# A change to a kernel

A Trainium2 kernel in raw Bass. Each change is traced through the code before it is run; then its result is given, and at the end why.

## The inputs

From the reference program:

~~~python
D_MODEL = 2048
BATCH = 1
SEQ = 256
DEPTH = 1
CONV_CH = 1024
CONV_K = 31
N_HEADS = 8
QK_NOPE = 128
QK_ROPE = 64
V_HEAD = 128
QK_HEAD = QK_NOPE + QK_ROPE
Q_LORA = 768
KV_LORA = 512
ATTN_CH = N_HEADS * V_HEAD
MIX_WIDTH = CONV_CH + ATTN_CH
IN_COLS = 2 * CONV_CH + Q_LORA + KV_LORA + QK_ROPE
ROPE_THETA = 10000.0
Q_BLOCK = 128
D_FF = ((8 * D_MODEL // 3 + 255) // 256) * 256
EPS = 1e-6
POOL_WIDTH = D_MODEL // 2
POOL_WINDOWS = (2, 4, 8, 16)
POOL_GROUP = POOL_WIDTH // len(POOL_WINDOWS)
LRU_WIDTH = D_MODEL // 2
LRU_HEADS = 8
LRU_HEAD_DIM = LRU_WIDTH // LRU_HEADS
CONV_WIDTH = 4
LRU_C = 8.0
MIX_WIDTH_2 = POOL_WIDTH + LRU_WIDTH
IN_PROJ_WIDTH = POOL_WIDTH + 2 * LRU_WIDTH
PEER_HEADS = 8
PEER_N_KEYS = 128
PEER_N_EXPERTS = PEER_N_KEYS * PEER_N_KEYS
PEER_D_KEY = 256
PEER_HALF = PEER_D_KEY // 2
PEER_TOPK = 16
PEER_CHUNK = 128
_drawn_inputs = setup_inputs
def setup_inputs(seed=0):
    out = dict(first_inputs(seed))
    for name, value in second_inputs(seed + 1).items():
        if name != "x":
            out[name + "_2"] = value
    return out
def setup_inputs(seed=0):
    import zlib
    import numpy as np
    out = dict(_drawn_inputs(seed))
    spreads = {}
    factors = {'conv_ln_b': 3.154,
     'norm1_g_2': 3.928,
     'pool_b_2': 7.617,
     'pool_scale_2': 18.987,
     'conv_b_2': 12.506,
     'gate_a_b_2': 64.0,
     'gate_x_b_2': 50.406,
     'norm2_g_2': 30.272,
     'norm_f_g_2': 7.851}
    for name, (base, spread) in spreads.items():
        noise = np.random.default_rng([zlib.crc32(name.encode()), seed]).standard_normal(out[name].shape)
        drawn = base * np.exp(spread * noise) if base else spread * noise
        out[name] = __import__('jax').numpy.asarray(drawn.astype(out[name].dtype))
    for name, factor in factors.items():
        out[name] = (out[name] * factor).astype(out[name].dtype)
    return out
~~~

## The kernel

This version passes the check below. Parts that the changes do not touch are left out, as marked.

~~~python
from contextlib import ExitStack
import numpy as np
import concourse.bass as bass
from concourse import mybir
ALU = mybir.AluOpType
ACT = mybir.ActivationFunctionType
AX = mybir.AxisListType
F32 = mybir.dt.float32
F32R = mybir.dt.float32r
I32 = mybir.dt.int32
U32 = mybir.dt.uint32
P = 128
S = 256
TT = S // P
D = 2048
DT = D // P
CONV_CH = 1024
CT = CONV_CH // P
CONV_K = 31
HEADS = 8
NOPE, ROPE, VH = 128, 64, 128
QK = NOPE + ROPE
QLT = 768 // P
KVT = 512 // P
DFF = 5632
FT = DFF // P
EPS = 1e-6
# ... lines 28 to 36 left out
TOPK = 16
HSLOTS = TT * TOPK
# ... lines 39 to 44 left out
KU = 8
CG = 256
HCH = 16
CHUNKS = [(c, min(HCH, FT - c)) for c in range(0, FT, HCH)]
def unit_plan():
# ... lines 50 to 54 left out
    unit, piece, plain, free = {}, {}, {}, []
    n_piece = n_plain = 0
    for name, n, split in seq:
        unit[name], piece[name], plain[name] = len(free), n_piece, n_plain
        for _ in range(n):
# ... lines 60 to 62 left out
            else:
                n_plain += 1
# ... lines 65 to 71 stand in the diff
LATE = ("ffn", "n1", "n2")
SPLITS = {"in1": 0, "out1": 1, "ffn": 2, "in2": 3, "out2": 4}
# ... lines 74 to 81 left out
def param_columns():
    at, col = {}, 0
# ... lines 84 to 88 left out
def build(nc, A, out):
    PC, NPARAM = param_columns()
    n_param_dmas = sum(len(t) for t in PARAM_TILES)
    with ExitStack() as ctx:
        def sem(name):
            return ctx.enter_context(nc.semaphore(name))
# ... lines 95 to 101 left out
        def sb(name, region, start, shape, dt=F32):
            return nc.alloc_sbuf_tensor_at(name, shape, dt, offset=place[region] + 4 * start)
# ... lines 104 to 106 left out
        xhi = sb("xhi", "xhi", 0, [P, DT, S], F32R)
        xlo = sb("xlo", "xlo", 0, [P, DT, S], F32R)
        res = sb("res", "res", 0, [P, DT, S])
        tmp = sb("tmp", "tmp", 0, [P, DT, S])
        mix = sb("mix", "mix", 0, [P, DT, S])
        r_at = [0]
        def keep(name, shape, dt=F32):
            n = int(np.prod(shape[1:]))
            t = sb(name, "rest", r_at[0], shape, dt)
            r_at[0] += -(-n // 8) * 8
            assert r_at[0] <= 4736
            return t
        par = keep("par", [P, NPARAM])
        ident = keep("ident", [P, P])
        ones = keep("ones", [P, P])
        rotT = keep("rotT", [ROPE, ROPE])
        mask = keep("mask", [P, 3, P])
        meansq = keep("meansq", [P, S])
        invms = keep("invms", [P, S])
        rstd = keep("rstd", [P, S])
        small = keep("small", [P, 64])
        halfpi = keep("halfpi", [P, 1])
        iota16 = keep("iota16", [P, TOPK])
        dot_r = keep("dot_r", [P, DOTS])
        idx_r = keep("idx_r", [P, GR], I32)
        w_r = keep("w_r", [P, HSLOTS])
        gate = keep("gate", [P, SLOTS])
        expert = keep("expert", [P, SLOTS], I32)
        dots = keep("dots", [P, SLOTS])
        sq_sum = keep("sq_sum", [P, 2, S])
        sq_r = keep("sq_r", [P, 2, 2, S])
# ... lines 138 to 143 stand in the diff
        kv_lat = sb("kv_lat", "arena", 5872, [P, KVT, S])
        k_raw = sb("k_raw", "arena", 6896, [P, S])
# ... lines 146 to 176 left out
        row = [sb(f"row{n}", ("res", "xlo")[n // 2], n % 2 * D, [P, D]) for n in range(GR)]
# ... lines 178 to 188 left out
        cposf = sb("cposf", "xhi", 3904, [P, 2, TT, TOPK])
        gain_f = sb("gain_f", "raw", 0, [P, D])
# ... lines 191 to 197 stand in the diff
        w_hi = sem("w_hi")
        w_lo = sem("w_lo")
        piece_used = sem("piece_used")
        plain_used = sem("plain_used")
        x_hi = sem("x_hi")
        x_lo = sem("x_lo")
        const_ready = sem("const_ready")
# ... lines 205 to 210 stand in the diff
        norm_sum = sem("norm_sum")
        norm_inv = sem("norm_inv")
        norm_rstd = sem("norm_rstd")
        norm_out = sem("norm_out")
        in1_ready = sem("in1_ready")
        u_ready = sem("u_ready")
        conv_step = sem("conv_step")
        mean_sum = sem("mean_sum")
        centred = sem("centred")
# ... lines 220 to 222 left out
        freq_done = sem("freq_done")
        trig_arg = sem("trig_arg")
# ... lines 225 to 229 left out
        s_max = sem("s_max")
        exp_ready = sem("exp_ready")
        prob_ready = sem("prob_ready")
        pT_done = sem("pT_done")
# ... lines 234 to 240 stand in the diff
        z_scaled = sem("z_scaled")
        z_hi = sem("z_hi")
# ... lines 243 to 247 left out
        res1_ready = sem("res1_ready")
# ... lines 249 to 253 left out
        res2_ready = sem("res2_ready")
# ... lines 255 to 298 left out
        def tiles_before(n):
            return sum(k for m, k in NORMS[:n] if m not in LATE)
        def two_tiles(a, g, i=None):
            return a[:, 2 * g:2 * g + 2, :] if i is None else a[:, bass.ds(i * 4 + 2 * g, 2), :]
        def col(name, t=0, n=1):
            return par[:, PC[name] + t:PC[name] + t + n]
# ... lines 305 to 312 left out
        IN1_COLS = [c for j in range(4) for c in (j * CG, CONV_CH + j * CG)] + [2 * CONV_CH + j * CG for j in range(5)]
        IN2_COLS = [CONV_CH + j * CG for j in range(4)] + [j * CG for j in range(4)] + [2 * CONV_CH + j * CG for j in range(4)]
        block = ctx.enter_context(nc.Block())
# ... lines 316 to 322 stand in the diff
                split, count = FREE[unit - RING]
                s = w_lo if split else plain_used
                if i is None:
                    sp.wait_ge(s, count)
                else:
                    sp.wait_ge(s, i * step + (count - step))
            def split_unit(unit, src, k=KU):
                dst = raw[:, unit % RING, 0:k * CG].rearrange("p (k c) -> p k c", k=k)
                sp.dma_start(dst, src).then_inc(slot_full[unit % RING], 16)
            def block_of(w, k0, k, cols, c=CG):
                return w[0, k0 * P:(k0 + k) * P, cols:cols + c].rearrange("(k p) c -> p k c", p=P)
            def group(unit, w, cols):
                for half in range(2):
                    slot_free(unit + half)
                    split_unit(unit + half, block_of(w, half * KU, KU, cols))
            def groups(unit, n, parts):
# ... lines 339 to 343 left out
                with sp.Fori(1, n) as i:
                    for j, (w, cols, step, k0, k) in enumerate(parts):
                        for half in range(2):
                            u = unit + 2 * j + half
# ... lines 348 to 355 stand in the diff
                    if name == "conv_w_lo":
                        src = A["conv_w"][0, 0:16, :]
                    elif name == "conv_w_hi":
                        src = A["conv_w"][0, 16:CONV_K, :]
                    else:
                        src = A[name][0]
                        if len(src.shape) == 1:
                            src = src.rearrange("(a n) -> a n", a=1)
# ... lines 364 to 369 stand in the diff
            u = UNIT0["kraw"]
            slot_free(u)
            c = 2 * CONV_CH + (QLT + KVT) * P
            sp.dma_start(plain(u, DT, ROPE), block_of(A["w_in"], 0, DT, c, ROPE)).then_inc(slot_full[u % RING], 16)
            for hd in range(HEADS):
                u = UNIT0["uq"] + hd
                slot_free(u)
                sp.dma_start(plain(u, QLT, QK), block_of(A["w_uq"], 0, QLT, hd * QK, QK)).then_inc(slot_full[u % RING], 16)
            for n in range(HEADS // 2):
# ... lines 379 to 381 left out
                sp.dma_start(plain(u, KVT, c), block_of(A["w_ukv"], 0, KVT, n * c, c)).then_inc(slot_full[u % RING], 16)
# ... lines 383 to 413 left out
        def _(pool):
            steps = [0]
            def link(ins):
                steps[0] += 1
                ins.then_inc(const_step, 1)
                pool.wait_ge(const_step, steps[0])
# ... lines 420 to 460 left out
            for n, table in enumerate(("peer_u_2", "peer_v_2")):
                with pool.Fori(0, PH) as hd:
                    for j in range(HSLOTS):
                        done = n * SLOTS + j
                        if n == 0 and j % TOPK == 0:
                            pool.wait_ge(sel_ready, hd * TT + (j // TOPK + 1))
# ... lines 467 to 474 left out
                                                     bass.IndirectOffsetOnAxis(ap=idx_r[:, j % GR:j % GR + 1], axis=0))\
                            .then_inc(row_full[j % GR], 16)
# ... lines 477 to 499 stand in the diff
                    pe.wait_ge(norm_inv, n)
                for t in range(tiles):
                    if t % 4 == 0:
                        pe.wait_ge(norm_sq, sq_count(n, t // 4))
                    last = mm(pnorm, ones[:], sq[:, t, :], start=(t == 0), stop=(t == tiles - 1))
                last.then_inc(norm_sum, 1)
            def wide_total(name):
                n = NI[name]
                pe.wait_ge(norm_inv, n)
# ... lines 509 to 515 stand in the diff
                    for f in range(2):
                        n = piece + 2 * half + f
# ... lines 518 to 523 stand in the diff
                        for t in range(k):
                            last = mm(banks[f][:, 0:S], wlo[:, n % 4, t, :], xh[:, half * k + t, :], start=False,
                                      stop=(half == 1 and t == k - 1))
                        last.then_inc(piece_used, 1)
            PAIRS = (pl[0:2], pl[2:4])
            def layer(piece, turns, ready, done=0, first=0, **k):
                with pe.Fori(first, turns) as i:
                    for j in range(2):
                        pe.wait_ge(ready, i * 2 + (done + j + 1))
# ... lines 533 to 542 stand in the diff
            pe.wait_ge(slot_full[u % RING], landed(u))
            pe.wait_ge(in1_ready, 14)
# ... lines 545 to 549 left out
            pe.wait_ge(norm_out, tiles_before(NI["q"] + 1))
            pe.wait_ge(in1_ready, 16)
            for hd in range(HEADS):
# ... lines 553 to 558 left out
                for t in range(QLT):
                    mm(pl[n][:, at:at + S], w[:, t, 0:NOPE], q_lat[:, t, :], start=(t == 0), stop=(t == QLT - 1))
# ... lines 561 to 566 stand in the diff
                u = UNIT0["ukv"] + n
# ... lines 568 to 574 left out
                for tt in range(TT):
                    for t in range(KVT):
# ... lines 577 to 591 stand in the diff
                    pe.wait_ge(s_ready, hd - 1)
                for qt, at, n in ((0, 0, P), (1, P, S)):
                    q = slice(qt * P, (qt + 1) * P)
                    mm(pl[hd % 2][:, at:at + n], q_nope[:, hd, q], k_nope[:, hd, 0:n], start=True, stop=False)
                    last = mm(pl[hd % 2][:, at:at + n], q_pe[0:ROPE, hd, q], k_pe[0:ROPE, 0:n], start=False, stop=True)
                last.then_inc(s_done, 1)
# ... lines 598 to 608 stand in the diff
                    pe.wait_ge(pT_ready, hd - 1)
# ... lines 610 to 615 stand in the diff
                v = slice(hd * VH, (hd + 1) * VH)
# ... lines 617 to 627 stand in the diff
                    k = pairs + 1
# ... lines 629 to 636 stand in the diff
                        pe.wait_ge(down_ready, 2 + 8 * c)
                    group(PIECE0[f"gu{c}"] + 4, PAIRS[1], i=i, step=8)
# ... lines 639 to 643 left out
                pe.wait_ge(gate_scaled, pairs + 1)
# ... lines 645 to 654 stand in the diff
            for n in range(2):
# ... lines 656 to 709 left out
            for n in range(PH):
# ... lines 711 to 715 left out
                if n == 0:
# ... lines 717 to 719 left out
                    for m in range(8):
                        t, f4 = m // 4, m % 4
# ... lines 722 to 729 left out
        def _(act):
            activation = nc.scalar.activation
            def copy(o, i):
                return nc.scalar.activation(o, i, ACT.Copy)
            def four(bank):
                return bank[:].rearrange("p (a b) -> p a b", a=4)
            def two(bank):
                return bank[:].rearrange("p (a b) -> p a b", a=2)
            def norm_squares(n, src, sq):
                tiles = NORMS[n][1]
                for t in range(0, tiles, 4):
                    e = min(t + 4, tiles)
                    activation(sq[:, t:e, :], src[:, t:e, :], ACT.Square).then_inc(norm_sq, 1)
            def norm_root(n):
                act.wait_ge(norm_inv, n + 1)
                if n:
                    act.wait_ge(norm_out, tiles_before(n))
                activation(rstd[:], invms[:], ACT.Sqrt).then_inc(norm_rstd, 1)
            def weights_hi(unit, piece, k=KU, i=None, step=0):
                for half in range(2):
                    u = unit + half
                    act.wait_ge(slot_full[u % RING], landed(u) if i is None else i * (2 * step) + landed(u))
                    w = raw[:, u % RING, 0:k * CG].rearrange("p (k f c) -> p k f c", k=k, f=2)
                    for f in range(2):
                        n = piece + 2 * half + f
# ... lines 755 to 784 stand in the diff
                a, b = PAIRS[g % 2]
# ... lines 786 to 797 left out
                activation(dst[:, 1, :], b[:, 0:S], fn).then_inc(in1_ready, 1)
            PAIRS = (pl[0:2], pl[2:4])
# ... lines 800 to 805 stand in the diff
            act.wait_ge(in1_ready, 15)
            norm_squares(NI["q"], q_lat, tmp)
# ... lines 808 to 810 left out
            for n in range(HEADS // 2):
                act.wait_ge(plain_used, PLAIN0["uq"] + 2 * n + 2)
# ... lines 813 to 832 stand in the diff
            act.wait_ge(conv_silu, CT)
            norm_squares(NI["conv"], mix, conv_a)
# ... lines 835 to 837 left out
            def exponentials(hd):
                b = hd % 2 * 512
                act.wait_ge(s_max, hd + 1)
# ... lines 841 to 843 left out
                activation(prob[:, b:b + P], score[:, b:b + P], ACT.Exp, bias=small[:, m:m + 1],
# ... lines 845 to 862 stand in the diff
            norm_root(NI["attn"])
            act.wait_ge(norm_out, tiles_before(NI["attn"] + 1))
            for t in range(0, DT, 4):
                copy(xhi[:, t:t + 4, :], mix[:, t:t + 4, :]).then_inc(x_hi, 1)
            def layer(name, turns, ready, dst, sq):
                u, n = UNIT0[name], PIECE0[name]
                act.sem_inc(ready, 2)
                def out(g, i=None):
                    act.wait_ge(piece_used, n + 4 * (g + 1) if i is None else i * 8 + (n + 4 * (g + 1)))
                    for a, fn, done in ((sq, ACT.Square, norm_sq), (dst, ACT.Copy, ready)):
                        for f in range(2):
                            t = 2 * g + f
                            d = a[:, t, :] if i is None else a[:, bass.ds(i * 4 + t, 1), :].rearrange("p a b -> p (a b)")
                            last = activation(d, PAIRS[g % 2][f][:, 0:S], fn)
                        last.then_inc(done, 1)
                weights_hi(u + 2, n + 4)
                out(0)
                with act.Fori(1, turns) as i:
                    weights_hi(u, n, i=i, step=8)
                    out(-1, i)
                    weights_hi(u + 2, n + 4, i=i, step=8)
                    out(0, i)
                out(2 * turns - 1)
# ... lines 886 to 892 stand in the diff
                def gate_out(i=None):
                    act.wait_ge(gate_scaled, pairs + 2 if i is None else i + (pairs + 2))
                    activation(silu[:], silu[:], ACT.Silu).then_inc(silu_ready, 1)
                def hidden_hi(at, i=None):
                    act.wait_ge(mul_ready, pairs + at + 2 if i is None else i + (pairs + at + 2))
                    d = hhi[:, 2 * at:2 * at + 2, :] if i is None else hhi[:, bass.ds(i * 2 + 2 * at, 2), :]
                    copy(d, hid[:]).then_inc(hid_hi, 1)
# ... lines 900 to 911 left out
                def down_squares(g, i=None):
                    if c + 1 < len(CHUNKS):
                        return
                    act.wait_ge(down_ready, 3 + 8 * c + g if i is None else i * 2 + (3 + 8 * c + g))
                    activation(two_tiles(mix, g, i), two_tiles(tmp, g, i), ACT.Square).then_inc(norm_sq, 1)
# ... lines 917 to 924 left out
                after = f"gu{c + 1}" if c + 1 < len(CHUNKS) else "in2a"
# ... lines 926 to 932 stand in the diff
                name, j = ("in2a", g) if g < 8 else ("in2b", g - 8)
# ... lines 934 to 942 left out
            act.wait_ge(x_lo, 4 * (SPLITS["in2"] + 1))
# ... lines 944 to 1029 left out
        def _(dve):
            V = nc.vector
            steps = [0]
            def link(ins):
                steps[0] += 1
                ins.then_inc(dve_step, 1)
                dve.wait_ge(dve_step, steps[0])
# ... lines 1037 to 1043 left out
            def norm_finish(n, src, gain, dst, d):
                norm_scale(n, d)
                for t in range(NORMS[n][1]):
                    V.scalar_tensor_tensor(dst[:, t, :], src[:, t, :], col(gain, t), rstd[:], ALU.mult, ALU.mult)\
                        .then_inc(norm_out, 1)
            def weights_lo(unit, piece, k=KU, i=None, step=0, between=None):
                for half in range(2):
                    u = unit + half
                    w = raw[:, u % RING, 0:k * CG].rearrange("p (k f c) -> p k f c", k=k, f=2)
                    for f in range(2):
                        n = piece + 2 * half + f
                        dve.wait_ge(w_hi, n + 1 if i is None else i * step + (n + 1))
                        V.tensor_tensor(wlo[:, n % 4, 0:k, :], w[:, :, f, :], whi[:, n % 4, 0:k, :].bitcast(F32), ALU.subtract)\
                            .then_inc(w_lo, 1)
                        if between:
                            between()
            def input_lo(name, src):
                for t in range(0, DT, 4):
                    dve.wait_ge(x_hi, 4 * SPLITS[name] + t // 4 + 1)
                    V.tensor_tensor(xlo[:, t:t + 4, :], src[:, t:t + 4, :], xhi[:, t:t + 4, :].bitcast(F32), ALU.subtract)\
                        .then_inc(x_lo, 1)
            TURN = 2 * np.pi
            T1 = 6.28125
            T2 = float(np.float32(np.round((TURN - T1) * 2.0 ** 21) / 2.0 ** 21))
            T3 = float(np.float32(TURN - T1 - T2))
            MAGIC = 1.5 * 2.0 ** 23
# ... lines 1070 to 1090 stand in the diff
            def add_taps(n):
                for k, c in taps[n_taps[0]:n_taps[0] + n]:
# ... lines 1093 to 1095 left out
                    else:
                        dve.wait_ge(conv_step, n_taps[0] - 1)
                        ins = V.scalar_tensor_tensor(conv_a[:, c, :], u, conv_tap(k, c), conv_a[:, c, :], ALU.mult, ALU.add)
                    ins.then_inc(conv_step, 1)
                    n_taps[0] += 1
            for g in range(1, len(IN1_COLS)):
                weights_lo(UNIT0["in1"] + 2 * g, PIECE0["in1"] + 4 * g, between=lambda: add_taps(4))
                if g % 2 == 0 and g <= 8:
                    j = g // 2 - 1
                    dve.wait_ge(in1_ready, 2 + g)
                    V.tensor_tensor(conv_u[:, 2 * j:2 * j + 2, CPAD:], conv_a[:, 2 * j:2 * j + 2, :], sig[:, j % 2], ALU.mult)\
# ... lines 1107 to 1112 stand in the diff
            dve.wait_ge(mean_sum, 1)
            link(V.tensor_scalar(mean_b[:], pg[2][:, 0:S], 1.0 / CONV_CH, None, ALU.mult))
            for c in range(CT):
                V.tensor_tensor(conv_a[:, c, :], conv_a[:, c, :], mean_b[:], ALU.subtract).then_inc(centred, 1)
            dve.wait_ge(centred, CT)
# ... lines 1118 to 1132 left out
            dve.wait_ge(const_ready, 7)
            def head_scores(hd):
                b = hd % 2 * 512
                m = 40 + hd % 2 * 4
                dve.wait_ge(s_done, hd + 1)
                if hd >= 2:
                    dve.wait_ge(exp_ready, 2 * (hd - 1))
                V.scalar_tensor_tensor(score[:, b:b + 3 * P], pl[hd % 2][:, 0:3 * P], SCALE,
                                       mask[:].rearrange("p a b -> p (a b)"), ALU.mult, ALU.add).then_inc(s_ready, 1)
                dve.wait_ge(s_ready, hd + 1)
                V.tensor_reduce(small[:, 48:49], score[:, b:b + P], AX.X, ALU.max)
# ... lines 1144 to 1155 stand in the diff
                dve.wait_ge(exp_ready, 2 * hd + 2)
                link(V.reciprocal(small[:, r:r + 2], small[:, m:m + 2]))
# ... lines 1158 to 1163 stand in the diff
            def layer(name, turns):
                u, n = UNIT0[name], PIECE0[name]
                weights_lo(u + 2, n + 4)
# ... lines 1167 to 1192 stand in the diff
            both = rstd[:].unsqueeze(1).broadcast_to([P, 2, S])
            pairs = 0
            for c, (t0, n) in enumerate(CHUNKS):
                u, pc = UNIT0[f"gu{c}"], PIECE0[f"gu{c}"]
                def scale_gates(i=None):
                    k = pairs + 1
                    dve.wait_ge(piece_used, pc + 4 if i is None else i * 8 + (pc + 4))
                    dve.wait_ge(mul_ready, k if i is None else i + k)
# ... lines 1201 to 1237 left out
                def down_out(g, i=None):
                    dve.wait_ge(piece_used, pd + 4 * (g + 1) if i is None else i * 8 + (pd + 4 * (g + 1)))
                    for f in range(2):
                        t = 2 * g + f
                        d = tmp[:, t, :] if i is None else tmp[:, bass.ds(i * 4 + t, 1), :].rearrange("p a b -> p (a b)")
                        bank = pl[2 * (g % 2) + f][:, 0:S]
# ... lines 1244 to 1252 left out
                pairs += n // 2
                if c + 1 < len(CHUNKS):
# ... lines 1255 to 1262 stand in the diff
            V.memset(l_x[:, :, 0:LPAD], 0.0)
            for g, w in enumerate(POOL_WINDOWS):
# ... lines 1265 to 1271 left out
            def in2_out(g):
                dve.wait_ge(piece_used, PIECE0["in2a"] + 4 * (g + 1))
# ... lines 1274 to 1298 left out
            def short_conv(c):
                dve.wait_ge(in2_ready, 2 + c // 2 + 1)
                for k in range(LCONV):
                    src, wk = l_x[:, c, k:k + S], col("conv_w_2", k * 8 + c)
# ... lines 1303 to 1310 left out
            def pool_group(g):
                w = POOL_WINDOWS[g]
                dve.wait_ge(in2_ready, 2 + 4 + g + 1)
                for f in (2 * g, 2 * g + 1):
                    cur, other, step = p_u[:, f, :], win[:], 1
# ... lines 1316 to 1532 left out
~~~

## The check

Each version is built for the chip and then run in the instruction-level simulator with its race detector on. The run must end, and the outputs must be finite and agree with the reference within bounds. A version can fail by a data race, a semaphore race, a deadlock, NaN or inf, wrong values, a read of memory that it has not written, or a refusal by the build. The simulator fills memory that was never written with NaN and refuses most reads of bytes that still belong to an earlier tile.

## Change 1, to the kernel above

~~~diff
--- before.py
+++ after.py
@@ -65,7 +65,7 @@
                 free.append((False, n_plain))
     return unit, piece, plain, free
 UNIT0, PIECE0, PLAIN0, FREE = unit_plan()
-NORMS = (("pre", 16), ("q", QLT), ("kv", KVT), ("ln", CT), ("conv", CT), ("attn", 8), ("post", 16),
+NORMS = (("q", QLT), ("kv", KVT), ("ln", CT), ("conv", CT), ("attn", 8), ("post", 16),
          ("ffn", 16), ("postf", 16), ("n1", 16), ("n2", 16))
 NI = {name: n for n, (name, _) in enumerate(NORMS)}
 WIDE = ("post", "ffn", "postf", "n1", "n2")
@@ -138,6 +138,8 @@
         CPAD = CONV_K - 1
         prow = sb("prow", "tmp", 0, [P, len(PARAM_TILES), P])
         xin = sb("xin", "mix", 0, [P, TT, D])
+        xn = sb("xn", "arena", 0, [P, TT, D])
+        xsq = sb("xsq", "xlo", 0, [P, TT, D])
         conv_a = sb("conv_a", "arena", 0, [P, CT, S])
         conv_u = sb("conv_u", "arena", 2048, [P, CT, CPAD + S])
         q_lat = sb("q_lat", "arena", 4336, [P, QLT, S])
@@ -191,7 +193,7 @@
         pl = [ctx.enter_context(nc.psum_tensor(f"pl{n}", [P, 512], F32)) for n in range(4)]
         pg = [ctx.enter_context(nc.psum_tensor(f"pg{n}", [P, 512], F32)) for n in range(4)]
         pnorm = pg[3][:, 0:S]
-        x_in = sem("x_in")
+        x_in = [sem(f"x_in{t}") for t in range(TT)]
         par_in = sem("par_in")
         pos_in = sem("pos_in")
         slot_full = [sem(f"slot_full{n}") for n in range(RING)]
@@ -205,6 +207,12 @@
         par_T = sem("par_T")
         par_ready = sem("par_ready")
         x_T = sem("x_T")
+        x_sq = sem("x_sq")
+        x_inv = sem("x_inv")
+        x_rstd = sem("x_rstd")
+        x_norm = sem("x_norm")
+        xn_T = sem("xn_T")
+        xn_ready = sem("xn_ready")
         res_ready = sem("res_ready")
         norm_sq = sem("norm_sq")
         sq_added = sem("sq_added")
@@ -234,7 +242,6 @@
         pT_ready = sem("pT_ready")
         o_done = sem("o_done")
         o_ready = sem("o_ready")
-        x_scaled = sem("x_scaled")
         gate_scaled = sem("gate_scaled")
         silu_scaled = sem("silu_scaled")
         gelu_ready = sem("gelu_ready")
@@ -316,7 +323,7 @@
         @block.sync
         def _(sp):
             for t in range(TT):
-                sp.dma_start(xin[:, t, :], A["x"][0, t * P:(t + 1) * P, :]).then_inc(x_in, 16)
+                sp.dma_start(xin[:, t, :], A["x"][0, t * P:(t + 1) * P, :]).then_inc(x_in[t], 16)
             def slot_free(unit, i=None, step=0):
                 if unit < RING:
                     return
@@ -348,8 +355,6 @@
                             slot_free(u + RING, i, 8)
                             src = w[0, (k0 + half * k) * P:(k0 + (half + 1) * k) * P, bass.ds(i * step + cols, CG)]
                             split_unit(u, src.rearrange("(k p) c -> p k c", p=P), k)
-            for n in range(2):
-                group(UNIT0["in1"] + 2 * n, A["w_in"], IN1_COLS[n])
             for t, tile in enumerate(PARAM_TILES):
                 r = 0
                 for name, rows in tile:
@@ -364,6 +369,8 @@
                     flat = src.rearrange("a n -> (a n)").rearrange("(r c) -> r c", c=P)
                     sp.dma_start(prow[r:r + rows, t, :], flat).then_inc(par_in, 16)
                     r += rows
+            for n in range(2):
+                group(UNIT0["in1"] + 2 * n, A["w_in"], IN1_COLS[n])
             sp.dma_start(angle[:].bitcast(I32), A["positions"].broadcast_to([P, S])).then_inc(pos_in, 16)
             for n in range(2, len(IN1_COLS)):
                 group(UNIT0["in1"] + 2 * n, A["w_in"], IN1_COLS[n])
@@ -477,23 +484,30 @@
         @block.tensor
         def _(pe):
             mm = nc.tensor.matmul
-            pe.wait_ge(const_ready, 4)
+            pe.wait_ge(const_ready, 2)
+            def x_tiles(src, t, f4, bank):
+                for f in range(4):
+                    c = (f4 * 4 + f) * P
+                    last = nc.tensor.transpose(bank[:, f * P:(f + 1) * P], src[:, t, c:c + P], ident[:])
+                return last
+            for n in range(8):
+                t, f4 = n // 4, n % 4
+                pe.wait_ge(x_in[t], 16)
+                if n >= 3:
+                    pe.wait_ge(res_ready, n - 2)
+                x_tiles(xin, t, f4, pg[n % 3]).then_inc(x_T, 1)
             pe.wait_ge(par_in, 16 * n_param_dmas)
             for t, tile in enumerate(PARAM_TILES):
                 rows = sum(r for _, r in tile)
                 c = PC[tile[0][0]]
                 last = nc.tensor.transpose(pl[0][:, c:c + rows], prow[0:rows, t, :], ident[0:rows, 0:rows])
             last.then_inc(par_T, 1)
-            mm(pl[1][0:ROPE, 0:1], small[0:1, 0:ROPE], ones[0:1, 0:1], start=True, stop=True).then_inc(freq_done, 1)
-            pe.wait_ge(x_in, 16 * TT)
-            banks = [pg[0], pg[1], pg[2], pl[2], pl[3], pg[0], pg[1], pg[2]]
-            for n, (t, f4) in enumerate((t, f4) for t in range(TT) for f4 in range(4)):
-                if n >= 5:
-                    pe.wait_ge(res_ready, n - 4)
-                for f in range(4):
-                    c = (f4 * 4 + f) * P
-                    last = nc.tensor.transpose(banks[n][:, f * P:(f + 1) * P], xin[:, t, c:c + P], ident[:])
-                last.then_inc(x_T, 1)
+            for n in range(8):
+                t, f4 = n // 4, n % 4
+                pe.wait_ge(x_norm, t + 1)
+                if n >= 3:
+                    pe.wait_ge(xn_ready, n - 2)
+                x_tiles(xn, t, f4, pl[1 + n % 3]).then_inc(xn_T, 1)
             def norm_total(n, sq):
                 tiles = NORMS[n][1]
                 if n:
@@ -509,7 +523,7 @@
                 pe.wait_ge(sq_added, 7 * (WIDE.index(name) + 1))
                 mm(pnorm, ones[:], sq_sum[:, 0, :], start=True, stop=False)
                 mm(pnorm, ones[:], sq_sum[:, 1, :], start=False, stop=True).then_inc(norm_sum, 1)
-            def group(piece, banks, xh=xhi, xl=xlo, k=KU, i=None, step=0, rest=None):
+            def group(piece, banks, xh=xhi, xl=xlo, k=KU, i=None, step=0, rest=None, arriving=None):
                 for half in range(2):
                     if half and rest:
                         pe.wait_ge(*rest)
@@ -518,6 +532,8 @@
                         pe.wait_ge(w_hi, n + 1 if i is None else i * step + (n + 1))
                         for t in range(k):
                             w, x = whi[:, n % 4, t, :], half * k + t
+                            if arriving and f == 0 and t % 4 == 0:
+                                pe.wait_ge(x_lo, 4 * SPLITS[arriving] + x // 4 + 1)
                             mm(banks[f][:, 0:S], w, xh[:, x, :], start=(half == 0 and t == 0), stop=False)
                             mm(banks[f][:, 0:S], w, xl[:, x, :], start=False, stop=False)
                         pe.wait_ge(w_lo, n + 1 if i is None else i * step + (n + 1))
@@ -533,10 +549,14 @@
                         group(piece + 4 * j, PAIRS[j], i=i, step=8, **k)
             def inputs(name):
                 pe.wait_ge(x_lo, 4 * (SPLITS[name] + 1))
-            norm_total(NI["pre"], tmp)
-            inputs("in1")
-            pe.wait_ge(par_ready, 2)
-            layer(PIECE0["in1"], 6, in1_ready)
+            pe.wait_ge(par_ready, 1)
+            pe.wait_ge(xn_ready, 8)
+            for j in range(2):
+                pe.wait_ge(in1_ready, j + 1)
+                group(PIECE0["in1"] + 4 * j, PAIRS[j], arriving="in1")
+            pe.wait_ge(const_ready, 4)
+            mm(pg[0][0:ROPE, 0:1], small[0:1, 0:ROPE], ones[0:1, 0:1], start=True, stop=True).then_inc(freq_done, 1)
+            layer(PIECE0["in1"], 6, in1_ready, first=1)
             pe.wait_ge(in1_ready, 13)
             group(PIECE0["in1"] + 48, PAIRS[0])
             u = UNIT0["kraw"]
@@ -561,6 +581,10 @@
                 for t in range(QLT):
                     last = mm(pg[n % 2][0:ROPE, at:at + S], w[:, t, NOPE:QK], q_lat[:, t, :], start=(t == 0), stop=(t == QLT - 1))
                 last.then_inc(plain_used, 1)
+            pe.wait_ge(conv_step, CONV_K * CT)
+            for t in range(CT):
+                last = mm(pg[2][:, 0:S], ones[:], conv_a[:, t, :], start=(t == 0), stop=(t == CT - 1))
+            last.then_inc(mean_sum, 1)
             pe.wait_ge(norm_out, tiles_before(NI["kv"] + 1))
             pe.wait_ge(q_ready, HEADS)
             for n in range(HEADS // 2):
@@ -577,15 +601,12 @@
                         last = mm(pg[tt][:, n % 2 * S:(n % 2 + 1) * S], kv_lat[:, t, tt * P:(tt + 1) * P],
                                   w[:, t, :, NOPE:NOPE + VH], start=(t == 0), stop=(t == KVT - 1))
                 last.then_inc(plain_used, 1)
+                if n == 1:
+                    norm_total(NI["ln"], tmp[:, 0:8, :])
             pe.wait_ge(kv_ready, 8)
             for n in range(4):
                 mm(pl[n][0:ROPE, :], rotT[:], q_pe[0:ROPE, 2 * n:2 * n + 2, :], start=True, stop=True)
             mm(pg[0][0:ROPE, 0:S], rotT[:], k_raw[0:ROPE, :], start=True, stop=True).then_inc(rot_done, 1)
-            pe.wait_ge(conv_step, CONV_K * CT)
-            for t in range(CT):
-                last = mm(pg[2][:, 0:S], ones[:], conv_a[:, t, :], start=(t == 0), stop=(t == CT - 1))
-            last.then_inc(mean_sum, 1)
-            norm_total(NI["ln"], tmp[:, 0:8, :])
             pe.wait_ge(roped, 1)
             def scores(hd):
                 if hd >= 2:
@@ -598,11 +619,8 @@
             prob = tmp[:, 8:12, :].rearrange("p a b -> p (a b)")
             probT = tmp[:, 12:16, :].rearrange("p a b -> p (a b)")
             scores(0)
+            scores(1)
             for hd in range(HEADS):
-                if hd + 1 < HEADS:
-                    scores(hd + 1)
-                if hd == 1:
-                    norm_total(NI["conv"], conv_a)
                 b = hd % 2 * 512
                 pe.wait_ge(prob_ready, hd + 1)
                 if hd >= 2:
@@ -610,6 +628,8 @@
                 for n in range(3):
                     last = nc.tensor.transpose(pl[2 + hd % 2][:, n * P:(n + 1) * P], prob[:, b + n * P:b + (n + 1) * P], ident[:])
                 last.then_inc(pT_done, 1)
+                if hd + 2 < HEADS:
+                    scores(hd + 2)
                 pe.wait_ge(pT_ready, hd + 1)
                 if hd >= 2:
                     pe.wait_ge(o_ready, hd - 1)
@@ -617,11 +637,12 @@
                 mm(pg[1 + hd % 2][:, 0:S], v_tok[:, 0, v], probT[:, b:b + S], start=True, stop=False, skip_group_check=True)
                 mm(pg[1 + hd % 2][:, P:S], v_tok[:, 1, v], probT[:, b + S:b + S + P], start=False, stop=True,
                    skip_group_check=True).then_inc(o_done, 1)
+                if hd == 1:
+                    norm_total(NI["conv"], conv_a)
             norm_total(NI["attn"], tmp)
             inputs("out1")
             layer(PIECE0["out1"], 4, out1_ready)
             wide_total("post")
-            inputs("ffn")
             pairs = 0
             for c, (t0, n) in enumerate(CHUNKS):
                 def gates_ups(i=None):
@@ -629,8 +650,9 @@
                     pe.wait_ge(gate_scaled, k if i is None else i + k)
                     if c:
                         pe.wait_ge(down_ready, 1 + 8 * c)
-                    group(PIECE0[f"gu{c}"], PAIRS[0], i=i, step=8)
-                    if c == 0 and i is None:
+                    first = c == 0 and i is None
+                    group(PIECE0[f"gu{c}"], PAIRS[0], i=i, step=8, arriving="ffn" if first else None)
+                    if first:
                         wide_total("ffn")
                     pe.wait_ge(mul_ready, k if i is None else i + k)
                     if c:
@@ -645,10 +667,9 @@
                 pe.wait_ge(hid_lo, pairs - n // 4 + 1)
                 layer(PIECE0[f"down{c}"], 4, down_ready, 8 * c, xh=hhi, xl=hlo, k=n // 2, rest=(hid_lo, pairs + 1))
             wide_total("postf")
-            inputs("in2")
             for j in range(2):
                 pe.wait_ge(in2_ready, j + 1)
-                group(PIECE0["in2a"] + 4 * j, PAIRS[j])
+                group(PIECE0["in2a"] + 4 * j, PAIRS[j], arriving="in2")
                 if j == 0:
                     wide_total("n1")
             layer(PIECE0["in2a"], 4, in2_ready, first=1)
@@ -755,30 +776,30 @@
                         if n >= 4:
                             act.wait_ge(piece_used, n - 3 if i is None else i * step + (n - 3))
                         copy(whi[:, n % 4, 0:k, :], w[:, :, f, :]).then_inc(w_hi, 1)
-            def input_hi(norm, scaled=None):
-                for t in range(0, DT, 4):
-                    if scaled is None:
-                        act.wait_ge(norm_out, tiles_before(NI[norm]) + t + 4)
-                    else:
-                        act.wait_ge(x_scaled, scaled + t + 4)
-                    copy(xhi[:, t:t + 4, :], mix[:, t:t + 4, :]).then_inc(x_hi, 1)
-                    if scaled is not None:
-                        for k in (t, t + 2):
-                            activation(tmp[:, k:k + 2, :], res[:, k:k + 2, :], ACT.Square).then_inc(norm_sq, 1)
+            def input_hi(ready, gain):
+                for t4 in range(0, DT, 4):
+                    act.wait_ge(ready, t4 // 4 + 1)
+                    for t in range(t4, t4 + 4):
+                        last = activation(xhi[:, t, :], res[:, t, :], ACT.Copy, scale=col(gain, t))
+                    last.then_inc(x_hi, 1)
+                    for t in (t4, t4 + 2):
+                        activation(tmp[:, t:t + 2, :], res[:, t:t + 2, :], ACT.Square).then_inc(norm_sq, 1)
+            for t in range(TT):
+                act.wait_ge(x_in[t], 16)
+                activation(xsq[:, t, :], xin[:, t, :], ACT.Square, accum_out=small[:, 48 + t:49 + t]).then_inc(x_sq, 1)
+                for f4 in range(4):
+                    n = 4 * t + f4
+                    act.wait_ge(x_T, n + 1)
+                    copy(res[:, f4 * 4:f4 * 4 + 4, t * P:(t + 1) * P], four(pg[n % 3])).then_inc(res_ready, 1)
+                    if f4 == 1:
+                        act.wait_ge(x_inv, t + 1)
+                        activation(small[:, 52 + t:53 + t], small[:, 50 + t:51 + t], ACT.Sqrt).then_inc(x_rstd, 1)
             act.wait_ge(par_T, 1)
             copy(par[:], pl[0][:, 0:NPARAM]).then_inc(par_ready, 1)
-            act.wait_ge(freq_done, 1)
-            copy(small[0:ROPE, 32:33], pl[1][0:ROPE, 0:1]).then_inc(par_ready, 1)
-            banks = [pg[0], pg[1], pg[2], pl[2], pl[3], pg[0], pg[1], pg[2]]
-            for n in range(8):
-                act.wait_ge(x_T, n + 1)
-                t, f4 = n // 4, n % 4
-                copy(res[:, f4 * 4:f4 * 4 + 4, t * P:(t + 1) * P], four(banks[n])).then_inc(res_ready, 1)
-            act.wait_ge(res_ready, 8)
-            norm_squares(NI["pre"], res, tmp)
             weights_hi(UNIT0["in1"], PIECE0["in1"])
-            norm_root(NI["pre"])
-            input_hi("pre")
+            for t in range(0, DT, 4):
+                act.wait_ge(xn_ready, 4 + t // 4 + 1)
+                copy(xhi[:, t:t + 4, :], mix[:, t:t + 4, :]).then_inc(x_hi, 1)
             act.sem_inc(in1_ready, 2)
             def in1_out(g):
                 act.wait_ge(piece_used, PIECE0["in1"] + 4 * (g + 1))
@@ -800,6 +821,9 @@
             for g in range(1, len(IN1_COLS)):
                 weights_hi(UNIT0["in1"] + 2 * g, PIECE0["in1"] + 4 * g)
                 in1_out(g - 1)
+                if g == 2:
+                    act.wait_ge(freq_done, 1)
+                    copy(small[0:ROPE, 32:33], pg[0][0:ROPE, 0:1]).then_inc(par_ready, 1)
             in1_out(len(IN1_COLS) - 1)
             act.wait_ge(plain_used, PLAIN0["kraw"] + 1)
             copy(k_raw[0:ROPE, :], pl[2][0:ROPE, 0:S]).then_inc(in1_ready, 1)
@@ -813,20 +837,21 @@
                 copy(q_nope[:, 2 * n:2 * n + 2, :], two(pl[n])).then_inc(q_ready, 1)
                 copy(q_pe[0:ROPE, 2 * n:2 * n + 2, :], pg[n % 2][0:ROPE, :].rearrange("p (a b) -> p a b", a=2))\
                     .then_inc(q_ready, 1)
+            act.wait_ge(centred, CT)
+            act.wait_ge(norm_sum, NI["kv"] + 1)
+            norm_squares(NI["ln"], conv_a, tmp)
             for n in range(HEADS // 2):
+                if n == 2:
+                    norm_root(NI["ln"])
                 act.wait_ge(plain_used, PLAIN0["ukv"] + n + 1)
                 copy(k_nope[:, 2 * n:2 * n + 2, :], two(pl[n])).then_inc(kv_ready, 1)
                 if n % 2:
                     for a in range(2):
                         copy(v_tok[:, a, n // 2 * 512:(n // 2 + 1) * 512], pg[a][:]).then_inc(kv_ready, 1)
-            act.wait_ge(centred, CT)
-            act.wait_ge(norm_sum, NI["kv"] + 1)
-            norm_squares(NI["ln"], conv_a, tmp)
             act.wait_ge(const_ready, 7)
             act.wait_ge(trig_arg, 2)
             activation(sinT[0:ROPE, :], sinT[0:ROPE, :], ACT.Sin).then_inc(trig_ready, 1)
             activation(cosT[0:ROPE, :], cosT[0:ROPE, :], ACT.Sin, bias=halfpi[0:ROPE, :], scale=-1.0).then_inc(trig_ready, 1)
-            norm_root(NI["ln"])
             act.wait_ge(norm_out, tiles_before(NI["ln"] + 1))
             for c in range(CT):
                 activation(mix[:, c, :], conv_a[:, c, :], ACT.Silu, bias=col("conv_ln_b", c)).then_inc(conv_silu, 1)
@@ -845,18 +870,22 @@
                            accum_out=small[:, m + 2:m + 3]).then_inc(exp_ready, 1)
                 activation(prob[:, b + P:b + 3 * P], score[:, b + P:b + 3 * P], ACT.Exp, bias=small[:, m + 1:m + 2],
                            accum_out=small[:, m + 3:m + 4]).then_inc(exp_ready, 1)
+            def outputs(hd):
+                act.wait_ge(o_done, hd + 1)
+                copy(mix[:, 8 + hd, :], pg[1 + hd % 2][:, 0:S]).then_inc(o_ready, 1)
             exponentials(0)
             for hd in range(HEADS):
                 if hd + 1 < HEADS:
                     exponentials(hd + 1)
-                if hd == 1:
-                    norm_root(NI["conv"])
                 act.wait_ge(pT_done, hd + 1)
                 if hd >= 2:
                     act.wait_ge(o_done, hd - 1)
                 copy(probT[:, hd % 2 * 512:hd % 2 * 512 + 3 * P], pl[2 + hd % 2][:, 0:3 * P]).then_inc(pT_ready, 1)
-                act.wait_ge(o_done, hd + 1)
-                copy(mix[:, 8 + hd, :], pg[1 + hd % 2][:, 0:S]).then_inc(o_ready, 1)
+                if hd:
+                    outputs(hd - 1)
+                if hd == 1:
+                    norm_root(NI["conv"])
+            outputs(HEADS - 1)
             act.wait_ge(o_ready, HEADS)
             norm_squares(NI["attn"], mix[:, 8:16, :], tmp)
             weights_hi(UNIT0["out1"], PIECE0["out1"])
@@ -886,7 +915,7 @@
             layer("out1", 4, out1_ready, tmp, mix)
             weights_hi(UNIT0["gu0"], PIECE0["gu0"])
             norm_root(NI["post"])
-            input_hi("ffn", 0)
+            input_hi(res1_ready, "pre_ffn_norm")
             pairs = 0
             for c, (t0, n) in enumerate(CHUNKS):
                 u, pc = UNIT0[f"gu{c}"], PIECE0[f"gu{c}"]
@@ -926,7 +955,7 @@
                 weights_hi(UNIT0[after], PIECE0[after])
                 down_squares(7)
             norm_root(NI["postf"])
-            input_hi("n1", 16)
+            input_hi(res2_ready, "norm1_g_2")
             act.wait_ge(lam_abs, 1)
             activation(small[:, 0:8], small[:, 0:8], ACT.Exp, scale=-1.0).then_inc(lam_exp, 1)
             def in2_hi(g):
@@ -1070,21 +1099,22 @@
             a_ = angle[0:ROPE, :]
             s_ = sinT[0:ROPE, :]
             c_ = cosT[0:ROPE, :]
-            dve.wait_ge(pos_in, 16)
-            dve.wait_ge(par_ready, 2)
-            link(V.tensor_copy(c_, a_.bitcast(I32)))
-            link(V.tensor_scalar(a_, c_, small[0:ROPE, 32:33], None, ALU.mult))
-            link(V.tensor_scalar(s_, a_, 1.0 / TURN, None, ALU.mult))
-            link(V.tensor_scalar(s_, s_, MAGIC, None, ALU.add))
-            link(V.tensor_scalar(s_, s_, MAGIC, None, ALU.subtract))
-            for part in (T1, T2, T3):
-                link(V.scalar_tensor_tensor(a_, s_, -part, a_, ALU.mult, ALU.add))
-            V.tensor_scalar(s_, a_, 3.1415925, -3.1415925, ALU.min, ALU.max).then_inc(trig_arg, 1)
-            V.scalar_tensor_tensor(c_, a_, -1.0, a_, ALU.mult, ALU.max).then_inc(trig_arg, 1)
+            for t in range(TT):
+                dve.wait_ge(x_sq, t + 1)
+                link(V.tensor_scalar(small[:, 50 + t:51 + t], small[:, 48 + t:49 + t], 1.0 / D, EPS, ALU.mult, ALU.add))
+                V.reciprocal(small[:, 50 + t:51 + t], small[:, 50 + t:51 + t]).then_inc(x_inv, 1)
+                dve.wait_ge(x_rstd, t + 1)
+                V.tensor_scalar(xn[:, t, :], xin[:, t, :], small[:, 52 + t:53 + t], None, ALU.mult).then_inc(x_norm, 1)
+            weights_lo(UNIT0["in1"], PIECE0["in1"])
+            dve.wait_ge(par_ready, 1)
+            dve.wait_ge(x_T, 8)
+            dve.wait_ge(x_norm, TT)
+            for n in range(8):
+                t, f4 = n // 4, n % 4
+                dve.wait_ge(xn_T, n + 1)
+                V.tensor_tensor(mix[:, f4 * 4:f4 * 4 + 4, t * P:(t + 1) * P], pl[1 + n % 3][:].rearrange("p (a b) -> p a b", a=4),
+                                col("pre_mix_norm", f4 * 4, 4).unsqueeze(2).broadcast_to([P, 4, P]), ALU.mult).then_inc(xn_ready, 1)
             V.memset(conv_u[:, :, 0:CPAD], 0.0)
-            weights_lo(UNIT0["in1"], PIECE0["in1"])
-            dve.wait_ge(x_T, 8)
-            norm_finish(NI["pre"], res, "pre_mix_norm", mix, D)
             input_lo("in1", mix)
             taps = []
             n_taps = [0]
@@ -1107,6 +1137,17 @@
                         .then_inc(u_ready, 1)
                     dve.wait_ge(u_ready, j + 1)
                     taps += [(k, c) for k in range(CONV_K) for c in (2 * j, 2 * j + 1)]
+            dve.wait_ge(pos_in, 16)
+            dve.wait_ge(par_ready, 2)
+            link(V.tensor_copy(c_, a_.bitcast(I32)))
+            link(V.tensor_scalar(a_, c_, small[0:ROPE, 32:33], None, ALU.mult))
+            link(V.tensor_scalar(s_, a_, 1.0 / TURN, None, ALU.mult))
+            link(V.tensor_scalar(s_, s_, MAGIC, None, ALU.add))
+            link(V.tensor_scalar(s_, s_, MAGIC, None, ALU.subtract))
+            for part in (T1, T2, T3):
+                link(V.scalar_tensor_tensor(a_, s_, -part, a_, ALU.mult, ALU.add))
+            V.tensor_scalar(s_, a_, 3.1415925, -3.1415925, ALU.min, ALU.max).then_inc(trig_arg, 1)
+            V.scalar_tensor_tensor(c_, a_, -1.0, a_, ALU.mult, ALU.max).then_inc(trig_arg, 1)
             norm_finish(NI["q"], q_lat, "q_norm", q_lat, QLT * P)
             norm_finish(NI["kv"], kv_lat, "kv_norm", kv_lat, KVT * P)
             add_taps(len(taps))
@@ -1144,12 +1185,9 @@
                 link(V.tensor_reduce(small[:, 49:50], score[:, b + P:b + 3 * P], AX.X, ALU.max))
                 V.tensor_scalar(small[:, m:m + 2], small[:, 48:50], -1.0, None, ALU.mult).then_inc(s_max, 1)
             head_scores(0)
+            dve.wait_ge(s_max, 1)
+            head_scores(1)
             for hd in range(HEADS):
-                if hd + 1 < HEADS:
-                    dve.wait_ge(s_max, hd + 1)
-                    head_scores(hd + 1)
-                if hd == 1:
-                    norm_finish(NI["conv"], mix, "conv_out_norm", mix, CONV_CH)
                 b = hd % 2 * 512
                 m = 42 + hd % 2 * 4
                 r = 52 + hd % 2 * 2
@@ -1158,6 +1196,11 @@
                 link(V.tensor_scalar(prob[:, b:b + P], prob[:, b:b + P], small[:, r:r + 1], None, ALU.mult))
                 V.tensor_scalar(prob[:, b + P:b + 3 * P], prob[:, b + P:b + 3 * P], small[:, r + 1:r + 2], None, ALU.mult)\
                     .then_inc(prob_ready, 1)
+                if hd + 2 < HEADS:
+                    dve.wait_ge(s_max, hd + 2)
+                    head_scores(hd + 2)
+                if hd == 1:
+                    norm_finish(NI["conv"], mix, "conv_out_norm", mix, CONV_CH)
             weights_lo(UNIT0["out1"], PIECE0["out1"])
             norm_finish(NI["attn"], mix[:, 8:16, :], "attn_out_norm", mix[:, 8:16, :], HEADS * VH)
             input_lo("out1", mix)
@@ -1167,26 +1210,25 @@
                 with dve.Fori(1, turns) as i:
                     weights_lo(u, n, i=i, step=8)
                     weights_lo(u + 2, n + 4, i=i, step=8)
-            def residual(n, gain, ready, next_gain, scaled):
+            def residual(n, gain, ready, next_gain, name):
                 norm_scale(n, D)
-                for k in range(6):
+                for k in range(5):
                     if k < 4:
+                        f = slice(4 * k, 4 * k + 4)
                         for t in range(4 * k, 4 * k + 4):
                             V.scalar_tensor_tensor(tmp[:, t, :], tmp[:, t, :], col(gain, t), rstd[:], ALU.mult, ALU.mult)\
                                 .then_inc(norm_out, 1)
-                    if 1 <= k < 5:
-                        f = slice(4 * k - 4, 4 * k)
-                        dve.wait_ge(norm_out, tiles_before(n) + 4 * k)
+                        dve.wait_ge(norm_out, tiles_before(n) + 4 * k + 4)
                         V.tensor_tensor(res[:, f, :], res[:, f, :], tmp[:, f, :], ALU.add).then_inc(ready, 1)
-                    if k >= 2:
-                        dve.wait_ge(ready, k - 1)
-                        for t in range(4 * k - 8, 4 * k - 4):
-                            V.tensor_scalar(mix[:, t, :], res[:, t, :], col(next_gain, t), None, ALU.mult)\
-                                .then_inc(x_scaled, 1)
+                    if k:
+                        dve.wait_ge(x_hi, 4 * SPLITS[name] + k)
+                        for t in range(4 * k - 4, 4 * k):
+                            last = V.scalar_tensor_tensor(xlo[:, t, :], res[:, t, :], col(next_gain, t), xhi[:, t, :].bitcast(F32),
+                                                          ALU.mult, ALU.subtract)
+                        last.then_inc(x_lo, 1)
             layer("out1", 4)
             weights_lo(UNIT0["gu0"], PIECE0["gu0"])
-            residual(NI["post"], "post_mix_norm", res1_ready, "pre_ffn_norm", 0)
-            input_lo("ffn", mix)
+            residual(NI["post"], "post_mix_norm", res1_ready, "pre_ffn_norm", "ffn")
             dve.sem_inc(gate_scaled, 1)
             dve.sem_inc(mul_ready, 1)
             dve.sem_inc(down_ready, 2)
@@ -1255,8 +1297,7 @@
                     weights_lo(UNIT0[f"gu{c + 1}"], PIECE0[f"gu{c + 1}"])
                 down_out(7)
             weights_lo(UNIT0["in2a"], PIECE0["in2a"])
-            residual(NI["postf"], "post_ffn_norm", res2_ready, "norm1_g_2", 16)
-            input_lo("in2", mix)
+            residual(NI["postf"], "post_ffn_norm", res2_ready, "norm1_g_2", "in2")
             lam = col("lru_lambda_2", 0, 8)
             V.scalar_tensor_tensor(small[:, 0:8], lam, -1.0, lam, ALU.mult, ALU.max).then_inc(lam_abs, 1)
             V.memset(p_u[:, :, 0:WMAX], 0.0)
~~~

### Trace

1. The hunks, in order.
- NORMS loses "pre", so every NI index drops by one.
- `xn` (arena 0..4096 words) and `xsq` (in xlo) are new.
- `x_in` becomes one semaphore per tile. x_sq, x_inv, x_rstd, x_norm, xn_T and xn_ready are new, and x_scaled goes.
- SP loads parameters before the first in1 groups.
- PE transposes raw x through pg[0..2], then parameters to pl[0], then xn through pl[1..3]. The frequency matmul moves to pg[0], after two in1 groups.
- `group` gains `arriving`.
- PE's mean and ln totals move earlier. Attention runs scores two heads ahead, and the conv norm moves.
- ACT computes row statistics in small[:, 48:50] and roots in small[:, 52:54], and `input_hi` scales res directly. The frequency copy, ln squares and outputs move.
- DVE writes small[:, 50:52], xn and mix. The angle work moves after the conv loop, and `residual` writes xlo directly.

2. Per-tile loads and raw transposes. PE waits `pe.wait_ge(x_in[t], 16)`, with one DMA per semaphore. Trip n=3 reuses pg[0] after `res_ready` 1, and trip 7 reuses pg[1] after 5, which counts copies n=0..4, so bank n=4 is free. ACT copies in n order from pg[n % 3]. Closed.

3. xn chain. `V.tensor_scalar(xn[:, t, :], ...)` increments x_norm, and PE waits t+1. Bank trip n=3 waits xn_ready 1, and n=7 waits 5. DVE reads pl[1 + n % 3] after xn_T n+1 and writes mix, whose words are xin. Is xin still being read? `dve.wait_ge(x_T, 8)` covers PE, the x_rstd waits follow both ACT squares on an in-order queue and each waits for a value later than x_sq, and `dve.wait_ge(x_norm, TT)` covers DVE's own reads. Closed.

4. Arena overlap. xn covers words 0..4095, that is conv_a (0..2047) and most of conv_u (2048..4335). The `V.memset(conv_u[:, :, 0:CPAD], 0.0)` follows xn_T 8. conv_a is first written by in1_out, after PE groups that waited xn_ready 8. Closed. The places of angle, sinT and cosT are left out, so their overlap with xn cannot be formed.

5. Columns of `small`. Who else holds columns 48..53 at that time? The moved matmul reads `small[0:1, 0:ROPE]` with ROPE = 64. As stationary operand it has K=1 and M=64, so output partition m receives small[0, m]: the frequency row occupies all 64 columns of partition 0. The statistics span all 128 partitions, partition 0 included: `accum_out=small[:, 48 + t:49 + t]` from ACT, `small[:, 50 + t:51 + t]` from DVE, and `small[:, 52 + t:53 + t]` from ACT. For t = 0, 1 these are columns 48..53, and all lie in the row.

6. Is there an order that lets the row be used first? Before the change, PE read the row before the x transposes, and attention was the later user of columns 40..49 and 52..55. Now PE reads it after `pe.wait_ge(xn_ready, 8)` and both early groups. xn_ready 8 implies x_norm 2, x_rstd 2, x_inv 2 and x_sq 2. So the writes to all six statistics columns come before the matmul. Even with the row written first, elements 48..53 reach it as sums, inverses and roots.

7. Could the row be written after the statistics? PE awaits it with `pe.wait_ge(const_ready, 4)`, now placed just before the matmul; the setup producing it is in left-out lines. ACT's program begins with `act.wait_ge(x_in[t], 16)`, signalled by an SP DMA, and then the square with its accumulator at column 48. No wait on const_ready precedes it. DVE's first printed statistics wait is `dve.wait_ge(x_sq, t + 1)`, also without a constant. PE's opening const_ready 2 cannot order ACT's t=0 write either, because that square awaits no PE signal. So the constant setup's write of columns 48..53 on partition 0 and the ACT/DVE writes have nothing between them. The engines run independently and synchronise only through semaphores, as the Trainium skill's architecture page states. This is a write-write race. If the setup lands last, it instead replaces partition 0's statistics.

8. The frequency bank and copy. pg[0] was last read by ACT copy n=6, before ACT's in1_ready increment, which PE awaits. ACT copies after freq_done 1 at g == 2, and DVE waits par_ready 2 after the conv loop. PE reaches the matmul after two groups, whose weights_hi are at g=0 and g=1, so no cycle arises. The bank is sound; the source row is not.

9. Split inputs. `input_hi` writes xhi from res after res1_ready, and DVE waits `4 * SPLITS[name] + k` before subtracting. For ffn the counts are 9..12. PE waits x_lo 9 at x=0, 10 at x=4, then 11 and 12 in half 1. x_lo k follows x_hi k, so both operands are covered. f=1 follows f=0 and is ordered in each half. `xhi` bitcast and the column scalar are SBUF operands on VectorE. Closed.

10. Attention ahead by two. Head 2's scores overwrite pl[0] after `s_ready` 1. DVE's head_scores(2) overwrites score at b=0 after exp_ready 2, and `dve.wait_ge(s_max, 2)` protects columns 48:50. At hd=1 PE issues scores(3) before waiting pT_ready 2. ACT's exponentials(2) needs s_max 3, given at DVE hd=0. The conv total then has norm_inv from DVE after head_scores(3). No cycle in the printed lines.

11. The ln norm. ACT now takes `norm_root(NI["ln"])` at n == 2, inside the kv copies that PE needs for kv_ready 8 and rot_done. This is sound if DVE finishes ln before its rope waits; those lines are left out, so no finding.

12. Weighing. The conflict over columns 48..53 of row 0 is the only fault found. It arises at the start, on the first accumulator write at column 48, and nothing orders that write with the frequency setup. The race detector is expected to report it. If the setup happened to be ordered first by an unseen line, six frequencies would still be replaced, so rotary values would be wrong. A data race is forecast, with wrong values as the fallback.

Verdict before the run: it fails with a data race (chance of passing: 5 in 100).

### Result

The version failed with a data race.

~~~text
RaceCondition: Single-core race (core 0)
WRITE(small_65) without proper synchronization with prior op WRITE(small_65) which is Pool instruction #45, but this WRITE is only synchronized with Pool instructions through #4.
Prior Instruction I-774 :  PL Memset out=[dt.float32@small_65_set+48:[[64, 1], [1, 1]]] mode=Const constant=1008981770 
Current Instruction I-6900 : ACT Activation wait:S[x_in0]>=16 out=[dt.float32@xsq_79_set:[[4096, 128], [1, 2048]], dt.float32@small_65_set+48:[[64, 128], [1, 1]]] in=[dt.float32@xin_77_set:[[4096, 128], [1, 2048]], 0, 1, 0] func=ActivationFunctionType.Square  update:S[x_sq]++1
~~~

## Trying a fix

Step 7 found this race: Pool instruction #45's memset at `small_65` +48 and I-6900's accumulator write, which awaits only `x_in0`. All six statistics columns need storage outside the frequency row; `meansq`, `invms` and `rstd` have no printed use before the "q" norm.

~~~diff
--- before.py
+++ after.py
@@ -787,5 +787,5 @@
             for t in range(TT):
                 act.wait_ge(x_in[t], 16)
-                activation(xsq[:, t, :], xin[:, t, :], ACT.Square, accum_out=small[:, 48 + t:49 + t]).then_inc(x_sq, 1)
+                activation(xsq[:, t, :], xin[:, t, :], ACT.Square, accum_out=meansq[:, t:t + 1]).then_inc(x_sq, 1)
                 for f4 in range(4):
                     n = 4 * t + f4
@@ -794,5 +794,5 @@
                     if f4 == 1:
                         act.wait_ge(x_inv, t + 1)
-                        activation(small[:, 52 + t:53 + t], small[:, 50 + t:51 + t], ACT.Sqrt).then_inc(x_rstd, 1)
+                        activation(rstd[:, t:t + 1], invms[:, t:t + 1], ACT.Sqrt).then_inc(x_rstd, 1)
             act.wait_ge(par_T, 1)
             copy(par[:], pl[0][:, 0:NPARAM]).then_inc(par_ready, 1)
@@ -1102,8 +1102,8 @@
             for t in range(TT):
                 dve.wait_ge(x_sq, t + 1)
-                link(V.tensor_scalar(small[:, 50 + t:51 + t], small[:, 48 + t:49 + t], 1.0 / D, EPS, ALU.mult, ALU.add))
-                V.reciprocal(small[:, 50 + t:51 + t], small[:, 50 + t:51 + t]).then_inc(x_inv, 1)
+                link(V.tensor_scalar(invms[:, t:t + 1], meansq[:, t:t + 1], 1.0 / D, EPS, ALU.mult, ALU.add))
+                V.reciprocal(invms[:, t:t + 1], invms[:, t:t + 1]).then_inc(x_inv, 1)
                 dve.wait_ge(x_rstd, t + 1)
-                V.tensor_scalar(xn[:, t, :], xin[:, t, :], small[:, 52 + t:53 + t], None, ALU.mult).then_inc(x_norm, 1)
+                V.tensor_scalar(xn[:, t, :], xin[:, t, :], rstd[:, t:t + 1], None, ALU.mult).then_inc(x_norm, 1)
             weights_lo(UNIT0["in1"], PIECE0["in1"])
             dve.wait_ge(par_ready, 1)
~~~

The statistics no longer touch the frequency row, and no space is added. Before the "q" norm reuses these tensors, DVE has passed `x_sq` and `x_rstd`, and ACT has passed `xn_ready`, which follows `x_norm` 2. The remaining risks are an early use of these tensors in left-out setup, or a second fault in the rearranged norms and attention that the first race hid. Passing is more likely than not. Chance of passing: 77 in 100.

The patched version passed the check.

The pass confirms that the race is gone and that no fault it hid shows in this check; the patched version was not run on a chip. The patch cures the fault: row and statistics share no bytes, and no wait is added. No overlap and no part of the change is given up. An early use of `meansq`, `invms` or `rstd` in left-out setup was a risk the forecast named; the simulator met no conflict there.

## Why change 1 failed

Two engines' writes to one word need a semaphore between them: the message shows it, and by the Trainium skill's architecture page engines synchronise only through semaphores. Before the change nothing printed wrote columns 48..53 of `small` so early. `pe.wait_ge(const_ready, 4)` guarded PE's read of the row, and attention's columns stand behind `dve.wait_ge(const_ready, 7)`.

A chip could be harmed (not run). If Pool is first, six frequencies become statistics; if it lands between a statistic's write and its use, partition 0's normalisation is wrong. Only a landing after the last use and before PE's read would be harmless.

The trace in hindsight. Steps 5 and 7 decided it: the row spans all 64 columns, and ACT's first square waits on no constant.

Read as what the total waits for, step 10 is false in "The conv total then has norm_inv from DVE after head_scores(3)": `pe.wait_ge(norm_inv, n)` with `NI["conv"]` = 3 needs norm_inv 3, the count that `norm_root` awaits for ln, before attention. The count after head_scores(3) is 4, which `norm_root` awaits for conv.

Step 7's setup order rested on left-out Pool lines; the message confirms it for column 48. Steps 4 and 11 also stopped at left-out lines, and the patched version's pass settles those doubts for the simulator only. Step 12's wrong-values fallback was not run; it is the same fault, and the patched version has it no longer.

To carry over. When a change puts early statistics into spare columns of a shared scratch tile, or delays a read of that tile's constants, list every writer and reader of those columns and find what orders each with the new write. Then check that no value is overwritten before its last read: a wait for the constants before the first square would order these writes and still leave PE reading statistics as frequencies.
